# A change to a kernel

A Trainium2 kernel in Tile for eight cores. Each change is traced through the code before it is run; then its result is given, and at the end why.

## The inputs

From the reference program:

~~~python
D_MODEL = 2048
BATCH = 1
SEQ = 256
DEPTH = 2
N_MIXERS = 2
BLOCK = 128
A_HEADS = 32
A_KV_HEADS = 4
A_HEAD_DIM = 64
A_GROUP = A_HEADS // A_KV_HEADS
WINDOW = 128
A_QKV_DIM = (A_HEADS + 2 * A_KV_HEADS) * A_HEAD_DIM
B_HEADS = 16
B_HEAD_DIM = 64
B_V_DIM = 2 * B_HEAD_DIM
B_QKV_DIM = B_HEADS * (2 * B_HEAD_DIM + 2 * B_HEAD_DIM + B_V_DIM)
P_HEADS = 8
N_KEYS = 128
N_EXPERTS = N_KEYS * N_KEYS
P_TOPK = 16
P_KEY_DIM = 256
P_HALF = P_KEY_DIM // 2
P_CHUNK = 128
LN_EPS = 1e-5
NEG = -1e30
ALPHA = (2.0 * DEPTH) ** 0.25
BETA = (8.0 * DEPTH) ** -0.25
N_A_LAYERS = (DEPTH + 1) // 2
N_B_LAYERS = DEPTH // 2
kernel_name = "hybrid_swa_sink_diffattn_peer_deepnorm"
_drawn_inputs = setup_float32
def setup_float32(seed: int = 0) -> dict:
    key = jax.random.key(0)
    ks = jax.random.split(key, 20)
    f32 = jnp.float32
    D = D_MODEL
    nrm = lambda k, shape, scale: jax.random.normal(k, shape, f32) * scale
    return {
        'x': nrm(ks[0], (BATCH, SEQ, D), 1.0),
        'a_w_qkv': nrm(ks[1], (N_A_LAYERS, D, A_QKV_DIM), D ** -0.5),
        'a_sinks': nrm(ks[2], (N_A_LAYERS, A_HEADS), 0.5),
        'a_w_o': nrm(ks[3], (N_A_LAYERS, A_HEADS * A_HEAD_DIM, D), BETA * (A_HEADS * A_HEAD_DIM) ** -0.5),
        'b_w_qkv': nrm(ks[4], (N_B_LAYERS, D, B_QKV_DIM), D ** -0.5),
        'b_lambda_q1': nrm(ks[5], (N_B_LAYERS, B_HEAD_DIM), 0.1),
        'b_lambda_k1': nrm(ks[6], (N_B_LAYERS, B_HEAD_DIM), 0.1),
        'b_lambda_q2': nrm(ks[7], (N_B_LAYERS, B_HEAD_DIM), 0.1),
        'b_lambda_k2': nrm(ks[8], (N_B_LAYERS, B_HEAD_DIM), 0.1),
        'b_subln_g': 1.0 + nrm(ks[9], (N_B_LAYERS, B_V_DIM), 0.02),
        'b_w_o': nrm(ks[10], (N_B_LAYERS, B_HEADS * B_V_DIM, D), BETA * (B_HEADS * B_V_DIM) ** -0.5),
        'ln1_g': 1.0 + nrm(ks[11], (DEPTH, D), 0.02),
        'ln1_b': nrm(ks[12], (DEPTH, D), 0.02),
        'ln2_g': 1.0 + nrm(ks[13], (DEPTH, D), 0.02),
        'ln2_b': nrm(ks[14], (DEPTH, D), 0.02),
        'peer_w_q': nrm(ks[15], (DEPTH, D, P_HEADS * P_KEY_DIM), D ** -0.5),
        'peer_subkeys': nrm(ks[16], (DEPTH, P_HEADS, 2, N_KEYS, P_HALF), P_HALF ** -0.5),
        'peer_u': nrm(ks[17], (DEPTH, N_EXPERTS, D), D ** -0.5),
        'peer_v': nrm(ks[18], (DEPTH, N_EXPERTS, D), BETA * P_HEADS ** -0.5),
    }
def setup_float32(seed=0):
    import zlib
    import numpy as np
    out = dict(_drawn_inputs(seed))
    spreads = {}
    factors = {'a_sinks': 3.848,
     'b_lambda_q1': 8.0,
     'b_lambda_q2': 3.446,
     'b_lambda_k2': 4.894,
     'b_subln_g': 7.927}
    for name, (base, spread) in spreads.items():
        noise = np.random.default_rng([zlib.crc32(name.encode()), seed]).standard_normal(out[name].shape)
        drawn = base * np.exp(spread * noise) if base else spread * noise
        out[name] = __import__('jax').numpy.asarray(drawn.astype(out[name].dtype))
    for name, factor in factors.items():
        out[name] = (out[name] * factor).astype(out[name].dtype)
    return out
def setup_inputs():
    return {k: jnp.asarray(v).astype(jnp.bfloat16) for k, v in setup_float32(0).items()}
~~~

## The kernel

This version passes the check below. Parts that the changes do not touch are left out, as marked.

~~~python
import math
import ml_dtypes
import numpy as np
import concourse.bass as bass
import concourse.tile as tile
from concourse import mybir
F32 = mybir.dt.float32
BF = mybir.dt.bfloat16
U32 = mybir.dt.uint32
ALU = mybir.AluOpType
ACT = mybir.ActivationFunctionType
AX = mybir.AxisListType
# ... lines 13 to 17 left out
def input_shard_spec():
    return {
# ... lines 20 to 22 left out
        "peer_w_q": (None, None, ALL),
# ... lines 24 to 29 left out
def kernel(tc: tile.TileContext, ins: dict, outs: list) -> None:
    K(tc, ins, outs).run()
class K:
    def __init__(self, tc, ins, outs):
        self.tc, self.ins, self.out = tc, ins, outs[0]
        self.nc = tc.nc
        self.loads = []
    def run(self):
        tc = self.tc
# ... lines 39 to 45 stand in the diff
            tc.sbuf_pool(name="sml", bufs=2) as self.sml,
            tc.psum_pool(name="vac", bufs=2) as self.vacp,
            tc.psum_pool(name="acc", bufs=3) as self.accp,
            tc.psum_pool(name="tpp", bufs=1) as self.tpp,
            tc.psum_pool(name="tpu", bufs=2) as self.tpup,
        ):
            with tc.manual_schedule(engines={mybir.EngineType.PE}):
                self.body()
    def acc(self):
        return self.accp.tile([128, 512], F32, name="acc")
    def vac(self):
# ... lines 57 to 71 stand in the diff
        c = mybir.DependencyClass.Sync if sync else mybir.DependencyClass.NoSync
        self.tc.add_manual_dep(inst.ins, prev.ins.name, mybir.DependencyInfo(c, mybir.DependencyReason.DATA))
    def stream(self):
        self.nstream = (getattr(self, "nstream", -1) + 1) % 3
# ... lines 76 to 134 stand in the diff
        un = self.load_u(1, 0, 16)
# ... lines 136 to 144 stand in the diff
        gap(2.5)
        x0 = next(n0)
        gap(4.5)
        for _ in self.qkv1(0, x0):
            pass
        s0 = diff(0)
# ... lines 151 to 193 stand in the diff
        next(n1)
        g0 = self.build_g(l0)
        gap(0.5)
        next(g0)
        gap(1.5)
        xT[1] = next(n1)
        gap(3)
        act, gr = self.ffn_in(1, xT, g0, act)
        self.drain(self.v0)
# ... lines 203 to 216 stand in the diff
    def ffn_in(self, l, xT, g0=None, act=None):
# ... lines 218 to 229 stand in the diff
        r1 = self.route(xT[1])
        next(r1)
        gap(0.5)
        l1 = next(r1)
        self.push(self.a_gen(1, xT[1], act))
        if g0 is None:
            gap(6)
            g0 = self.build_g(l0)
            next(g0)
            gap(5)
            gr[0] = next(g0)
        self.v0 = self.push(self.v_gen(0, act, gr[0], l))
        gap(5 if l == 0 else 11)
        g1 = self.build_g(l1)
        next(g1)
        gap(5)
        gr[1] = next(g1)
        return act, gr
    def consts(self):
        nc, cst = self.nc, self.cst
        ins = self.ins
        sl = np.concatenate([slopes(32).reshape(8, 4), slopes(16).reshape(8, 2)], axis=1).astype(np.float32)
        slt = nc.inline_tensor(np.ascontiguousarray(sl), "slopes")
        slope = cst.tile([128, 6], F32, name="slope")
        nc.sync.dma_start(out=slope[:], in_=slt[bass.ds(self.pid, 1), :].to_broadcast([128, 6]))
        dd = self.bt("rec", [128, 3, 256], F32)
        nc.gpsimd.iota(
            dd[:, 2], pattern=[[1, 256]], base=-128, channel_multiplier=-1, allow_small_or_imprecise_dtypes=True
        )
        nc.gpsimd.affine_select(
            out=dd[:, 1], in_=dd[:, 2], compare_op=ALU.is_ge, fill=NEG, base=128, pattern=[[-1, 256]], channel_multiplier=1
        )
# ... lines 262 to 268 stand in the diff
            hi, lo = (self.biasA[:, p, h % 2, h // 2, :] if h < 4 else self.biasB[:, p, h - 4, :] for p in range(2))
            nc.vector.tensor_scalar(out=hi, in0=src, scalar1=slope[:, h : h + 1], scalar2=None, op0=ALU.mult)
            nc.vector.scalar_tensor_tensor(
                out=lo, in0=src, scalar=slope[:, h : h + 1], in1=hi, op0=ALU.mult, op1=ALU.subtract
            )
        sk_b = cst.tile([128, 4], BF, name="sinkb")
        nc.gpsimd.dma_start(out=sk_b[:], in_=ins["a_sinks"][0:1, :].to_broadcast([128, 4]))
        self.sink = cst.tile([128, 2, 2], F32, name="sink")
        nc.vector.tensor_copy(out=self.sink[:], in_=sk_b[:].rearrange("p (j s) -> p s j", j=2))
        self.nsink = cst.tile([128, 2, 2], F32, name="nsink")
        nc.vector.tensor_scalar(out=self.nsink[:], in0=self.sink[:], scalar1=-1.0, scalar2=None, op0=ALU.mult)
    def consts1(self):
        nc, cst = self.nc, self.cst
        ins = self.ins
        blk = np.kron(np.eye(16), np.ones((8, 8))).astype(np.float32) / 2048.0
        self.blk = cst.tile([128, 128], F32, name="blk")
        nc.gpsimd.dma_start(out=self.blk[:], in_=nc.inline_tensor(blk, "blk")[:, :])
        sel = np.tile(np.eye(8), (1, 16)).astype(ml_dtypes.bfloat16)
        self.sel = cst.tile([8, 128], BF, name="sel")
        nc.gpsimd.dma_start(out=self.sel[:], in_=nc.inline_tensor(sel, "sel")[:, :])
        self.iota16 = cst.tile([128, 16], F32, name="iota16")
# ... lines 290 to 292 left out
        self.iota = cst.tile([128, 128, 16], BF, name="iota")
# ... lines 294 to 296 left out
        self.eps = cst.tile([128, 1], F32, name="eps")
        nc.vector.memset(self.eps[:], EPS)
    def consts2(self):
        nc, cst = self.nc, self.cst
        ins = self.ins
        lam = self.att.tile([128, 4, 64], BF, name="pd")
        for i, n in enumerate(["b_lambda_q1", "b_lambda_k1", "b_lambda_q2", "b_lambda_k2"]):
            nc.gpsimd.dma_start(out=lam[:, i, :], in_=ins[n][0:1, :].to_broadcast([128, 64]))
        lprod = self.att.tile([128, 2, 64], F32, name="pT", bufs=2)
        for c in range(2):
            nc.vector.tensor_tensor(out=lprod[:, c, :], in0=lam[:, 2 * c, :], in1=lam[:, 2 * c + 1, :], op=ALU.mult)
        ls = cst.tile([128, 2], F32, name="ls")
        nc.vector.reduce_sum(out=ls[:], in_=lprod[:], axis=AX.X)
        le = cst.tile([128, 2], F32, name="le")
        nc.scalar.activation(le[:], ls[:], ACT.Exp)
        self.lam_init = 0.8 - 0.6 * math.exp(-0.3)
        self.neglam = cst.tile([128, 1], F32, name="neglam")
        nc.vector.tensor_tensor(out=self.neglam[:], in0=le[:, 1:2], in1=le[:, 0:1], op=ALU.subtract)
        nc.vector.tensor_scalar(out=self.neglam[:], in0=self.neglam[:], scalar1=-self.lam_init, scalar2=None, op0=ALU.add)
        gb = cst.tile([128, 128], BF, name="gb")
        nc.gpsimd.dma_start(out=gb[:], in_=ins["b_subln_g"][0:1, :].to_broadcast([128, 128]))
        self.subg = cst.tile([128, 128], F32, name="subg")
        nc.vector.tensor_scalar(out=self.subg[:], in0=gb[:], scalar1=1.0 - self.lam_init, scalar2=None, op0=ALU.mult)
    def start(self):
        nc = self.nc
        self.table(None)
# ... lines 323 to 343 stand in the diff
        xr = x[0].rearrange("t (q n) -> (t q) n", q=8)
        for t in range(2):
            xob = self.med.tile([128, 256], BF, name="xb")
            nc.sync.dma_start(out=xob[:], in_=xr[bass.ds(self.pid * 128 + t * 1024, 128), :])
            self.xown[t] = self.med.tile([128, 256], F32, name="xo", bufs=4)
            nc.vector.tensor_copy(out=self.xown[t][:], in_=xob[:])
# ... lines 350 to 372 stand in the diff
        self.wo = []
        for j in range(2):
            w = self.wt([128, 2048])
            self.load(w[:], src[:, j, :])
            self.wo.append(w)
    def load_mid(self, l):
        nc, ins = self.nc, self.ins
        eng = nc.sync if l else nc.gpsimd
        self.ln_prev = getattr(self, "ln", None)
        gq = self.att.tile([8, 4, 256], BF, name="gq")
        for i, n in enumerate(("ln1_g", "ln1_b", "ln2_g", "ln2_b")):
# ... lines 384 to 390 stand in the diff
            nc.scalar.copy(out=lnv[:, 2 * h : 2 * h + 2, :].rearrange("q i n -> q (i n)"), in_=ps[:])
        self.ln = {n: lnv[:, i, :] for i, n in enumerate(("ln1_g", "ln1_b", "ln2_g", "ln2_b"))}
# ... lines 393 to 409 stand in the diff
        for i in range(lo, hi):
            t = self.ust.tile([128, 2048], BF, name="un")
            self.load(t[:], self.ins["peer_u"][l, i * 128 : (i + 1) * 128, :])
            un.append(t)
        return un
    def u_gen(self, l, un):
# ... lines 416 to 437 stand in the diff
        for h in range(2):
            for ip in range(8):
                v = self.wt([128, 2, 1024])
                self.load(
                    v[:],
                    self.ins["peer_v"][l, ip * 256 : (ip + 1) * 256, h * 1024 : (h + 1) * 1024].rearrange(
                        "(i p) n -> p i n", p=128
                    ),
                )
                self.v[l, ip, h] = v
    def projT(self, xT, wl, lo, ps):
        nc = self.nc
# ... lines 450 to 484 stand in the diff
        kn = 128 * nk
        ko = 256 - kn
        qT, kT, vv = self.qT[b], self.kT, self.vv
        oT = att.tile([128, 2, 128], BF, name="oT", bufs=2)
        pr = att.tile([128, 2, 2, 256], BF, name="pr", bufs=2)
# ... lines 490 to 496 stand in the diff
                nc.tensor.matmul(
                    pv, lhsT=self.ident[:], rhs=self.biasA[:, p, s, :, ko : ko + kn], start=p == 0, stop=False
                )
            for j in range(2):
                for k in range(nk):
                    nc.tensor.matmul(
                        ps[:, j * 256 + k * 128 : j * 256 + (k + 1) * 128],
                        lhsT=qT[s * 64 : s * 64 + 64, j, :],
                        rhs=kT[k][s * 64 : s * 64 + 64, :],
# ... lines 506 to 532 left out
        pT = att.tile([128, 2, 2, 2, 128], BF, name="pT", bufs=2)
        po = self.acc()
        for k in range(nk):
            p = self.tp()
            for s in range(2):
                for j in range(2):
                    nc.tensor.transpose(p[:, s * 2 + j, :], pr[:, s, j, k * 128 : (k + 1) * 128], self.ident[:])
            nc.vector.tensor_copy(out=pT[:, k], in_=p[:, 0:4, :].rearrange("p (s j) q -> p s j q", s=2))
        yield
        for s in range(2):
            for k in range(nk):
                nc.tensor.matmul(
                    po[s * 64 : s * 64 + 64, 0:256].rearrange("p (j q) -> p j q", j=2),
                    lhsT=vv[k][:],
                    rhs=pT[:, k, s],
                    start=k == 0,
                    stop=k == nk - 1,
                )
        nc.scalar.copy(out=oT[:], in_=po[:, 0:256].rearrange("p (j q) -> p j q", j=2))
        yield oT
    def qkv1(self, b, xT):
        nc, att = self.nc, self.att
# ... lines 555 to 570 stand in the diff
            nc.tensor.transpose(p[:, h, :], vT[:, h, :], self.ident[:])
        vv = att.tile([128, 2, 128], BF, name=f"vB{b}")
        nc.vector.tensor_copy(out=vv[:], in_=p[:, 0:2, :])
        self.qT[b], self.kT[b], self.vv[b] = qT, kT, vv
    def diff(self, b):
        nc, att, sml = self.nc, self.att, self.sml
        qT, kT, vv = self.qT[b], self.kT, self.vv
        nk = b + 1
        kn = 128 * nk
        ko = 256 - kn
        oT = att.tile([128, 2, 128], BF, name="oT", bufs=2)
        pr = att.tile([128, 2, 2, 256], BF, name="pr", bufs=2)
        nm = sml.tile([128, 2, 2], F32, name="nm")
        pss = []
        for c in range(2):
            ps = self.acc()
            pss.append(ps)
            pv = ps[:].rearrange("p (j k) -> p j k", j=2)[:, :, 0:kn]
            for p in range(2):
                nc.tensor.matmul(pv, lhsT=self.ident[:], rhs=self.biasB[:, p, :, ko : ko + kn], start=p == 0, stop=False)
            for h in range(2):
                for k in range(nk):
                    nc.tensor.matmul(
                        ps[:, h * 256 + k * 128 : h * 256 + (k + 1) * 128],
                        lhsT=qT[c * 64 : c * 64 + 64, h, :],
                        rhs=kT[k][c * 64 : c * 64 + 64, h, :],
# ... lines 597 to 614 left out
        pd = att.tile([128, 2, 256], BF, name="pd")
# ... lines 616 to 627 left out
        p = self.tp()
        for h in range(2):
            for k in range(nk):
                nc.tensor.transpose(p[:, h * 2 + k, :], pd[:, h, k * 128 : (k + 1) * 128], self.ident[:])
        pT = att.tile([128, 2, 2, 128], BF, name="pT", bufs=2)
# ... lines 633 to 636 left out
        po = self.acc()
        for h in range(2):
            for k in range(nk):
                nc.tensor.matmul(
                    po[:, h * 128 : (h + 1) * 128], lhsT=pT[:, h, k, :], rhs=vv[k][:, h, :], start=k == 0, stop=k == nk - 1
                )
        ss = sml.tile([128, 2], F32, name="ss")
        junk = att.tile([128, 128], BF, name="junk")
        ob = att.tile([128, 2, 128], BF, name="ob")
# ... lines 646 to 652 left out
                scalar=ss[:, h : h + 1],
                in1=self.subg[:],
                op0=ALU.mult,
                op1=ALU.mult,
            )
        yield
        p = self.tp()
        for h in range(2):
# ... lines 661 to 670 stand in the diff
            for j in range(2):
                nc.tensor.matmul(
                    ps[:], lhsT=oT[:, j, :], rhs=self.wo[j][:, q * 512 : (q + 1) * 512], start=j == 0, stop=j == 1
                )
            (nc.vector.tensor_copy if q % 2 else nc.scalar.copy)(
                out=part[:, 2 * q : 2 * q + 2, :].rearrange("p q n -> p (q n)"), in_=ps[:]
            )
        return part
    def reduce_scatter(self, part):
        tc = self.tc
        rec = self.bt("rec", [128, 8, 256])
        with tc.collective(replica_groups=RG, shared_outs=[rec[:]], sems=1, stream=self.stream()) as cc:
            inc = cc.remote_dma_broadcast_einops(
                rec[:], part[:], remote_sem=cc.sems[0], rearrange="R (S a) b c -> S (a b) R c"
            )
            cc.wait_inc(cc.sems[0], inc, acquire=[rec[:]])
        return rec
    def norm(self, b, rec, nm, ln, last_ln=False, pre=False):
        nc, sml = self.nc, self.sml
        xres = self.xown[b]
# ... lines 691 to 697 stand in the diff
            nc.vector.scalar_tensor_tensor(
                out=y[:], in0=xres[:], scalar=ALPHA, in1=ps, op0=ALU.mult, op1=ALU.add, accum_out=st[:, 0:1]
            )
            junk = self.med.tile([128, 256], BF, name="lnj", bufs=1)
            last = nc.scalar.activation(junk[:], y[:], ACT.Square, accum_out=st[:, 1:2])
        yield
        p2 = pst[:, 256:258]
        nc.tensor.matmul(p2, lhsT=self.blk[:], rhs=st[:], start=True, stop=True)
        with self.tc.high_priority(offset=400):
            ms = sml.tile([128, 2], F32, name="ms")
            nc.vector.tensor_copy(out=ms[:], in_=p2)
            var = sml.tile([128, 1], F32, name="var")
            nc.vector.scalar_tensor_tensor(
                out=var[:], in0=ms[:, 0:1], scalar=ms[:, 0:1], in1=ms[:, 1:2], op0=ALU.mult, op1=ALU.subtract
            )
            nc.vector.scalar_tensor_tensor(
                out=y[:], in0=y[:], scalar=ms[:, 0:1], in1=ln[nm + "_g"], op0=ALU.subtract, op1=ALU.mult
            )
            self.rsq(var[:], last if pre else None, -1.0)
            xb = self.med.tile([128, 256], BF, name="xb")
            nc.vector.scalar_tensor_tensor(
                out=xb[:], in0=y[:], scalar=var[:, 0:1], in1=ln[nm + "_b"], op0=ALU.mult, op1=ALU.add
            )
        xo = None
        if not last_ln:
            xo = self.med.tile([128, 256], F32, name="xo", bufs=4)
            nc.vector.scalar_tensor_tensor(
                out=xo[:], in0=y[:], scalar=var[:, 0:1], in1=ln[nm + "_b"], op0=ALU.mult, op1=ALU.add
            )
        self.xown[b], self.xb = xo, xb
        yield
        yield self.gather_xT(xb)
    def table(self, last):
        pre = self.nc.scalar.preload_act_table_set("natural_log_exp_and_others")
        if last is not None:
            self.after(pre, last, False)
        return pre
    def rsq(self, ap, last, scale):
        nc = self.nc
        ln = nc.scalar.activation(ap, ap, ACT.Ln, scale=scale, bias=self.eps[:, 0:1])
        if last is not None:
            pre = self.table(last)
            self.after(ln, pre, False)
        nc.scalar.activation(ap, ap, ACT.Exp, scale=-0.5)
    def gather_xT(self, xb):
# ... lines 743 to 749 stand in the diff
            src = p[:, k, :].rearrange("p (a q) -> p q a", q=8)
            (nc.vector.tensor_copy if k else nc.scalar.copy)(out=mv[:, k], in_=src)
        xT = self.bt("xT", [128, 8, 16, 16])
        flat = xT[:].rearrange("p r c t -> p r (c t)")
        with tc.collective(replica_groups=RG, shared_outs=[flat], sems=1, stream=self.stream()) as cc:
            inc = cc.remote_dma_broadcast_einops(
                flat, mine[:].rearrange("p c t -> p (c t)"), remote_sem=cc.sems[0], repeat="R p f -> S p R f"
            )
            cc.wait_inc(cc.sems[0], inc, acquire=[flat])
        return xT
    def route(self, xT):
        nc, tc, sml, med, att = self.nc, self.tc, self.sml, self.med, self.att
        qT = att.tile([128, 2, 128], BF, name="pqT", bufs=2)
        ps = self.acc()
        for c in range(2):
# ... lines 765 to 771 stand in the diff
        for c in range(2):
            nc.tensor.matmul(ps[:, c * 128 : (c + 1) * 128], lhsT=qT[:, c, :], rhs=self.skT[:, c, :], start=True, stop=True)
        nc.scalar.copy(out=rt[:, 0], in_=ps[:, 0:256])
        val = med.tile([128, 2, 16], F32, name="val")
        idx = med.tile([128, 2, 16], U32, name="idx")
        for c in range(2):
            self.top16(sc[:, c], scr[:, c], val[:, c], idx[:, c])
        idf = med.tile([128, 2, 16], BF, name="idf")
# ... lines 780 to 782 left out
        nc.vector.tensor_tensor(
            out=rt[:, 2].rearrange("p (a b) -> p a b", a=16),
# ... lines 785 to 788 left out
        self.top16(rt[:, 2], rt[:, 3], best[:], pos[:])
# ... lines 790 to 800 left out
        oh = att.tile([128, 2, 16, 16], BF, name="pd")
# ... lines 802 to 822 left out
    def build_g(self, lrec):
        nc, tc, med = self.nc, self.tc, self.med
        lk = med.tile([128, 3, 16], BF, name="lk")
        p = self.tp()
        for k in range(3):
            nc.tensor.transpose(
                p[:, 0, k * 16 : k * 16 + 16],
                lrec[:].rearrange("a r (j k) -> a (r j) k", k=3)[:, :, k],
                self.ident[0:16, 0:16],
            )
        nc.vector.tensor_copy(out=lk[:].rearrange("p k t -> p (k t)"), in_=p[:, 0, 0:48])
        A = self.bt("A", [128, 128, 16], bufs=1)
        B = self.bt("B", [128, 128, 16], bufs=1)
# ... lines 836 to 838 left out
        nc.vector.tensor_tensor(
            out=A[:], in0=lk[:, 0].unsqueeze(1).to_broadcast([128, 128, 16]), in1=self.iota[:], op=ALU.is_equal
        )
        nc.vector.tensor_tensor(out=A[:], in0=A[:], in1=lk[:, 2].unsqueeze(1).to_broadcast([128, 128, 16]), op=ALU.mult)
        yield
        gs = self.bt("part", [128, 8, 256])
        gv = gs[:].rearrange("p s (i t) -> p (s i) t", i=16)
        for g in range(4):
            if g:
                self.gap(0.5)
            ps = self.acc()
            for k in range(4):
                t = g * 4 + k
                nc.tensor.matmul(ps[:, k * 128 : (k + 1) * 128], lhsT=B[:, :, t], rhs=A[:, :, t], start=True, stop=True)
            (nc.vector.tensor_copy if g % 2 else nc.scalar.copy)(
                out=gv[:, :, g * 4 : (g + 1) * 4].rearrange("p i t -> p t i"), in_=ps[:].rearrange("p (t i) -> p t i", t=4)
            )
        gr = self.bt("rec", [128, 8, 256])
        with tc.collective(replica_groups=RG, shared_outs=[gr[:]], sems=1, stream=self.stream()) as cc:
            inc = cc.remote_dma_broadcast_einops(gr[:], gs[:], remote_sem=cc.sems[0], rearrange="R p S c -> S p R c")
            cc.wait_inc(cc.sems[0], inc, acquire=[gr[:]])
        yield gr
    def a_gen(self, b, xT, out):
        nc = self.nc
        act = out[b] = self.bt("act", [128, 16, 128])
        ut = self.ut
        for i in range(0, 16, 4):
            ps = self.vac()
            for k in range(4):
# ... lines 868 to 878 stand in the diff
            yield 1.06
    def v_gen(self, b, acts, gr, l):
        nc = self.nc
        act = acts[b]
        grv = gr[:].rearrange("p r (i a) -> p i r a", i=16)
        for i in range(0, 16, 4):
            av = act[:, i : i + 4].rearrange("p i (r a) -> p i r a", r=8)
            nc.vector.tensor_tensor(out=av, in0=av, in1=grv[:, i : i + 4], op=ALU.mult)
        part = self.part[b] = self.bt("part", [128, 8, 256])
        for q in range(4):
            ps = self.vac()
# ... lines 890 to 899 left out
            (nc.vector.tensor_copy if q % 2 else nc.scalar.copy)(
                out=part[:, 2 * q : 2 * q + 2, :].rearrange("p q n -> p (q n)"), in_=ps[:]
            )
            yield 1.05
    def top16(self, src, scr, val, idx):
        nc = self.nc
        nc.vector.max(out=val[:, 0:8], in_=src)
        nc.vector.max_index(out=idx[:, 0:8], in_max=val[:, 0:8], in_values=src)
        nc.vector.match_replace(out=scr, in_to_replace=val[:, 0:8], in_values=src, imm_value=-3.0e38)
        nc.vector.max(out=val[:, 8:16], in_=scr)
        nc.vector.max_index(out=idx[:, 8:16], in_max=val[:, 8:16], in_values=scr)
    def finish(self, b, xb):
        nc, tc = self.nc, self.tc
        ev = self.bt("xT", [128, 8, 256])
        with tc.collective(replica_groups=RG, shared_outs=[ev[:]], sems=1, stream=self.stream()) as cc:
            inc = cc.remote_dma_broadcast_einops(ev[:], xb[:], remote_sem=cc.sems[0], repeat="R p f -> S p R f")
# ... lines 916 to 918 left out
~~~

## The check

Each version is built for the chip and then run in the instruction-level simulator with its race detector on. The run must end, and the outputs must be finite and agree with the reference within bounds. A version can fail by a data race, a semaphore race, a deadlock, NaN or inf, wrong values, a read of memory that it has not written, or a refusal by the build. The simulator fills memory that was never written with NaN and refuses most reads of bytes that still belong to an earlier tile. Tile gives a tile its slot at its first write; tiles of one tag take their slots in the order in which the code first writes them, while other ready work may be reordered; a deadlock over slots is found when the kernel is built.

## Change 1, to the kernel above

~~~diff
--- before.py
+++ after.py
@@ -39,7 +39,7 @@
         with (
             tc.sbuf_pool(name="cst", bufs=1) as self.cst,
             tc.sbuf_pool(name="wp", bufs=23) as self.wp,
-            tc.sbuf_pool(name="ust", bufs=4) as self.ust,
+            tc.sbuf_pool(name="ust", bufs=6) as self.ust,
             tc.sbuf_pool(name="blk", bufs=2) as self.blkp,
             tc.sbuf_pool(name="med", bufs=2) as self.med,
             tc.sbuf_pool(name="att", bufs=1) as self.att,
@@ -57,15 +57,13 @@
         return self.vacp.tile([128, 512], F32, name="vac")
     def tp(self):
         return self.tpp.tile([128, 8, 128], BF, name="tp")
-    def tpu(self):
-        return self.tpup.tile([128, 8, 128], BF, name="tpu")
     def bt(self, tag, shape, dt=BF, bufs=2):
         return self.blkp.tile(shape, dt, name=tag, bufs=bufs)
     def wt(self, shape):
         return self.wp.tile(shape, BF, name="w")
     def load(self, out, in_):
         i = self.nc.sync.dma_start(out=out, in_=in_)
-        if len(self.loads) >= 2:
+        if len(self.loads) >= 10:
             self.after(i, self.loads[-2])
         self.loads.append(i)
     def after(self, inst, prev, sync=True):
@@ -76,59 +74,72 @@
         return self.nstream
     def gap(self, us):
         while us > 0 and self.queue:
+            kind, gen = self.queue[0]
+            if kind == "u" and len(self.queue) > 1 and self.queue[1][0] == "a" and len(self.ut) > self.apos:
+                self.turn = not self.turn
+                if self.turn:
+                    us -= next(self.queue[1][1])
+                    continue
             try:
-                us -= next(self.queue[0])
+                us -= next(gen)
             except StopIteration:
                 self.queue.pop(0)
     def drain(self, gen):
-        while gen in self.queue:
+        while any(g is gen for _, g in self.queue):
             self.gap(0.01)
-    def push(self, gen):
-        self.queue.append(gen)
+    def push(self, gen, kind=""):
+        if kind == "a":
+            self.apos = 0
+        self.queue.append((kind, gen))
         return gen
     def body(self):
+        self.queue, self.part, self.turn, self.apos, self.udve = [], {}, False, 0, True
+        self.qT, self.kT, self.vv = {}, {}, {}
+        gap, swa, diff = self.gap, self.swa, self.diff
+        self.start()
         self.pid = self.nc.sync.partition_id()
-        self.queue, self.part = [], {}
-        self.qT, self.kT, self.vv, self.qinst = {}, {}, {}, {}
-        gap, swa, diff = self.gap, self.swa, self.diff
-        xT = self.start()
+        self.consts()
         self.load_attn(0)
-        self.consts()
         self.load_own()
-        un = self.load_u(0, 0, 16)
-        u0 = self.push(self.u_gen(0, un))
+        un = self.load_u(0, 0, 11)
+        self.load_wq(0)
+        un += self.load_u(0, 11, 16)
         self.consts1()
-        for b in range(2):
-            self.qkv0(b, xT[b])
-        s0, s1 = swa(0), swa(1)
+        xT, rec = {}, {}
+        self.qkv0(0, self.x_T(0))
+        s0 = swa(0)
+        next(s0)
+        self.qkv0(1, self.x_T(1))
+        s1 = swa(1)
+        self.push(self.u_gen(0, un), "u")
         next(s0)
         next(s1)
+        o = next(s0)
+        gap(0.5)
+        rec[0] = self.reduce_scatter(self.wo_proj(o))
+        self.load_mid(0)
         self.consts2()
-        gap(3)
-        next(s0)
+        n0, n1 = (self.norm(b, rec, "ln1", self.ln) for b in range(2))
+        gap(1.6)
+        next(n0)
+        next(s1)
         gap(0.5)
-        next(s1)
-        part = self.wo_proj(s0)
-        rec, ln, xT = {}, {}, {}
-        rec[0] = self.reduce_scatter(part)
-        part = self.wo_proj(s1)
-        rec[1] = self.reduce_scatter(part)
+        next(n0)
+        o = next(s1)
         gap(1)
-        self.load_mid(0)
-        gap(0.5)
-        n0, n1 = (self.norm(b, rec[b], "ln1", self.ln) for b in range(2))
-        next(n0)
-        gap(1)
-        next(n0)
+        xT[0] = next(n0)
+        rec[1] = self.reduce_scatter(self.wo_proj(o))
+        gap(2)
+        act = {}
+        self.push(self.a_gen(0, xT[0], act), "a")
         gap(1)
         next(n1)
-        gap(0.5)
-        xT[0] = next(n0)
+        gap(1)
         next(n1)
-        gap(2)
+        gap(1.5)
         xT[1] = next(n1)
-        self.drain(u0)
-        act, gr = self.ffn_in(0, xT)
+        self.udve = False
+        act, gr = self.ffn_in(0, xT, None, act)
         self.load_attn(1)
         self.load_mid(1)
         self.load_wq(1)
@@ -136,9 +147,9 @@
         self.drain(self.v0)
         rec[0] = self.reduce_scatter(self.part[0])
         v1 = self.push(self.v_gen(1, act, gr[1], 0))
-        self.push(self.u_gen(1, un))
+        self.push(self.u_gen(1, un), "u")
         gap(6)
-        n0 = self.norm(0, rec[0], "ln2", self.ln_prev, pre=True)
+        n0 = self.norm(0, rec, "ln2", self.ln_prev, pre=True)
         next(n0)
         gap(1)
         next(n0)
@@ -151,43 +162,46 @@
         next(s0)
         self.drain(v1)
         rec[1] = self.reduce_scatter(self.part[1])
-        gap(2)
+        gap(1)
         next(s0)
         gap(1)
         next(s0)
         gap(1)
-        n1 = self.norm(1, rec[1], "ln2", self.ln_prev)
+        n1 = self.norm(1, rec, "ln2", self.ln_prev)
+        next(n1)
+        gap(0.6)
         next(n1)
         gap(0.5)
-        part = self.wo_proj(s0)
-        next(n1)
-        gap(1)
+        o = next(s0)
+        gap(0.6)
         x1 = next(n1)
-        rec[0] = self.reduce_scatter(part)
-        gap(4)
-        n0 = self.norm(0, rec[0], "ln1", self.ln)
+        rec[0] = self.reduce_scatter(self.wo_proj(o))
+        gap(3)
+        n0 = self.norm(0, rec, "ln1", self.ln)
         next(n0)
         g = self.qkv1(1, x1)
         next(g)
         next(n0)
+        next(g)
+        xT[0] = next(n0)
         for _ in g:
             pass
         s1 = diff(1)
-        xT[0] = next(n0)
         next(s1)
         act = {}
-        self.push(self.a_gen(0, xT[0], act))
-        gap(3.5)
-        next(s1)
-        gap(1)
+        self.push(self.a_gen(0, xT[0], act), "a")
+        gap(4)
         next(s1)
         gap(1)
         r0 = self.route(xT[0])
         next(r0)
-        part = self.wo_proj(s1)
+        next(s1)
         l0 = next(r0)
-        rec[1] = self.reduce_scatter(part)
-        n1 = self.norm(1, rec[1], "ln1", self.ln, pre=True)
+        gap(2)
+        o = next(s1)
+        gap(0.6)
+        rec[1] = self.reduce_scatter(self.wo_proj(o))
+        n1 = self.norm(1, rec, "ln1", self.ln, pre=True)
         gap(4.5)
         next(n1)
         gap(1)
@@ -203,14 +217,14 @@
         rec[0] = self.reduce_scatter(self.part[0])
         v1 = self.push(self.v_gen(1, act, gr[1], 1))
         gap(6)
-        n0 = self.norm(0, rec[0], "ln2", self.ln, True, True)
+        n0 = self.norm(0, rec, "ln2", self.ln, True, True)
         next(n0)
         gap(1)
         next(n0)
         self.finish(0, self.xb)
         self.drain(v1)
         rec[1] = self.reduce_scatter(self.part[1])
-        n1 = self.norm(1, rec[1], "ln2", self.ln, True)
+        n1 = self.norm(1, rec, "ln2", self.ln, True)
         next(n1)
         next(n1)
         self.finish(1, self.xb)
@@ -218,12 +232,10 @@
         gap = self.gap
         gr = {}
         if g0 is None:
-            act = {}
             r0 = self.route(xT[0])
             next(r0)
             gap(0.5)
             l0 = next(r0)
-            self.push(self.a_gen(0, xT[0], act))
             gap(4)
         else:
             gr[0] = next(g0)
@@ -262,7 +274,7 @@
         nc.gpsimd.affine_select(
             out=dd[:, 0], in_=dd[:, 1], compare_op=ALU.is_gt, fill=NEG, base=0, pattern=[[1, 256]], channel_multiplier=-1
         )
-        self.biasA = cst.tile([128, 2, 2, 2, 256], BF, name="biasA")
+        self.biasA = self.bt("A", [128, 2, 2, 2, 256], bufs=1)
         self.biasB = cst.tile([128, 2, 2, 256], BF, name="biasB")
         for h in range(6):
             src = dd[:, 0] if h < 4 else dd[:, 1]
@@ -323,21 +335,28 @@
         eye = np.eye(128, dtype=ml_dtypes.bfloat16)
         self.ident = self.cst.tile([128, 128], BF, name="ident")
         nc.sync.dma_start(out=self.ident[:], in_=nc.inline_tensor(eye, "eye")[:, :])
-        x = self.ins["x"]
-        xT = {}
-        xn = {}
-        for t in range(2):
-            xn[t] = self.bt("act", [128, 2048])
-            self.load(xn[t][:], x[0, t * 128 : (t + 1) * 128, :])
-        for t in range(2):
-            xT[t] = self.bt("xT", [128, 16, 128])
-            for g in range(2):
-                p = self.tpu()
-                for i in range(8):
-                    dc = g * 8 + i
-                    nc.tensor.transpose(p[:, i, :], xn[t][:, dc * 128 : (dc + 1) * 128], self.ident[:])
-                (nc.vector.tensor_copy if g else nc.scalar.copy)(out=xT[t][:, g * 8 : (g + 1) * 8, :], in_=p[:])
+        self.identf = self.cst.tile([128, 128], F32, name="identf")
+        nc.vector.tensor_copy(out=self.identf[:], in_=self.ident[:])
+        self.xn = {}
+        self.load_x(0)
+    def load_x(self, t):
+        self.xn[t] = self.bt("act", [128, 2048])
+        self.load(self.xn[t][:], self.ins["x"][0, t * 128 : (t + 1) * 128, :])
+    def x_T(self, t):
+        xT = self.bt("xT", [128, 8, 128, 2])
+        for g in range(2):
+            p = self.pairs(self.xn[t], g)
+            (self.nc.vector.tensor_copy if g else self.nc.scalar.copy)(out=self.fp(xT[:, g * 4 : (g + 1) * 4]), in_=p[:])
         return xT
+    def fp(self, ap):
+        return ap.rearrange("p c t k -> p (c t k)").bitcast(F32)
+    def pairs(self, t, g):
+        p = self.tpup.tile([128, 512], F32, name="tpu")
+        src = t[:].bitcast(F32)
+        for i in range(4):
+            c = g * 4 + i
+            self.nc.tensor.transpose(p[:, i * 128 : (i + 1) * 128], src[:, c * 128 : (c + 1) * 128], self.identf[:])
+        return p
     def load_own(self):
         nc, x = self.nc, self.ins["x"]
         self.xown = {}
@@ -350,23 +369,25 @@
     def load_attn(self, l):
         pid = self.pid
         if l == 0:
-            src = self.ins["a_w_qkv"][0].rearrange("(c p) n -> p c n", p=128)
+            src = self.ins["a_w_qkv"][0].rearrange("(c p k) n -> p c k n", p=128, k=2)
             kv = pid // 2
-            self.wkv = self.wt([128, 16, 128])
-            self.load(self.wkv[:, :, 0:64], src[:, :, bass.ds(kv * 64 + 2048, 64)])
-            self.load(self.wkv[:, :, 64:128], src[:, :, bass.ds(kv * 64 + 2304, 64)])
+            self.wkv = self.wt([128, 2, 8, 128])
+            for k in range(2):
+                self.load(self.wkv[:, k, :, 0:64], src[:, :, k, bass.ds(kv * 64 + 2048, 64)])
+                self.load(self.wkv[:, k, :, 64:128], src[:, :, k, bass.ds(kv * 64 + 2304, 64)])
             self.wqk = []
             for i in range(2):
                 w = self.wt([128, 8, 256])
-                self.load(w[:], src[:, i * 8 : i * 8 + 8, bass.ds(pid * 256, 256)])
+                self.load(w[:], src[:, :, i, bass.ds(pid * 256, 256)])
                 self.wqk.append(w)
+            self.load_x(1)
         else:
-            src = self.ins["b_w_qkv"][0].rearrange("(c p) n -> p c n", p=128)
+            src = self.ins["b_w_qkv"][0].rearrange("(c p k) n -> p c k n", p=128, k=2)
             self.wqk = []
             for k in range(3):
                 for i in range(2):
                     w = self.wt([128, 8, 256])
-                    self.load(w[:], src[:, i * 8 : i * 8 + 8, bass.ds(pid * 256 + k * 2048, 256)])
+                    self.load(w[:], src[:, :, i, bass.ds(pid * 256 + k * 2048, 256)])
                     self.wqk.append(w)
         nm = "a_w_o" if l == 0 else "b_w_o"
         src = self.ins[nm][0].rearrange("(j p) n -> p j n", p=128)
@@ -384,7 +405,7 @@
             eng.dma_start(out=gq[:, i, :], in_=ins[n][l].rearrange("(q n) -> q n", q=8))
         lnv = self.med.tile([128, 4, 256], BF, name="lnv")
         for h in range(2):
-            ps = self.vac()
+            ps = self.acc()
             nc.tensor.matmul(
                 ps[:], lhsT=self.sel[:], rhs=gq[:, 2 * h : 2 * h + 2, :].rearrange("q i n -> q (i n)"), start=True, stop=True
             )
@@ -393,17 +414,17 @@
         sk = self.med.tile([128, 2, 128], BF, name="sk")
         eng.dma_start(out=sk[:], in_=ins["peer_subkeys"][l, 0].rearrange("c k d -> k c d"))
         self.skT = self.med.tile([128, 2, 128], BF, name="skT")
-        p = self.tpu()
+        p = self.tpup.tile([128, 8, 128], BF, name="tpu")
         for c in range(2):
             nc.tensor.transpose(p[:, c, :], sk[:, c, :], self.ident[:])
         nc.vector.tensor_copy(out=self.skT[:], in_=p[:, 0:2, :])
     def load_wq(self, l):
         nc, ins = self.nc, self.ins
-        src = ins["peer_w_q"][l].rearrange("(c p) n -> p c n", p=128)
+        src = ins["peer_w_q"][l].rearrange("(c p k) n -> p c k n", p=128, k=2)
         self.wq = []
         for i in range(2):
             w = self.wt([128, 8, 256])
-            nc.sync.dma_start(out=w[:], in_=src[:, i * 8 : i * 8 + 8, :])
+            self.load(w[:], src[:, :, i, :])
             self.wq.append(w)
     def load_u(self, l, lo, hi):
         un = []
@@ -416,22 +437,18 @@
         nc = self.nc
         self.ut = ut = []
         for i in range(16):
-            t, u = un[i], self.wt([128, 16, 128])
+            t, u = un[i], self.wt([128, 8, 128, 2])
             for g in range(2):
-                p = self.tpu()
-                for k in range(8):
-                    dc = g * 8 + k
-                    nc.tensor.transpose(p[:, k, :], t[:, dc * 128 : (dc + 1) * 128], self.ident[:])
+                p = self.pairs(t, g)
                 with self.tc.high_priority(offset=-60):
-                    nc.vector.tensor_copy(out=u[:, g * 8 : g * 8 + 5, :], in_=p[:, 0:5])
-                    nc.scalar.copy(out=u[:, g * 8 + 5 : g * 8 + 8, :], in_=p[:, 5:8])
+                    (nc.vector.tensor_copy if g and self.udve else nc.scalar.copy)(
+                        out=self.fp(u[:, g * 4 : (g + 1) * 4]), in_=p[:]
+                    )
                 if g == 0:
                     yield 0.53
             ut.append(u)
             if i == 15:
                 self.load_v(l)
-            if i == 3 and l == 0:
-                self.load_wq(0)
             yield 0.53
     def load_v(self, l):
         self.v = getattr(self, "v", {})
@@ -450,35 +467,33 @@
         o = ps.rearrange("p (r a) -> p r a", r=8)
         for dc in range(16):
             nc.tensor.matmul(
-                o, lhsT=wl[dc // 8][:, dc % 8, lo : lo + 128], rhs=self.rhs(xT, dc), start=dc == 0, stop=dc == 15
+                o, lhsT=wl[dc % 2][:, dc // 2, lo : lo + 128], rhs=self.rhs(xT, dc), start=dc == 0, stop=dc == 15
             )
     def rhs(self, xT, dc):
-        if len(xT.shape) == 3:
-            return xT[:, dc, :].rearrange("p (r a) -> p r a", r=8)
+        if xT.shape[3] == 2:
+            return xT[:, dc // 2, :, dc % 2].rearrange("p (r a) -> p r a", r=8)
         return xT[:, :, dc, :]
     def qkv0(self, b, xT):
         nc, att = self.nc, self.att
         ps = self.acc()
         o = ps[:, 0:128].rearrange("p (r a) -> p r a", r=8)
         for dc in range(16):
-            nc.tensor.matmul(o, lhsT=self.wkv[:, dc, :], rhs=self.rhs(xT, dc), start=dc == 0, stop=dc == 15)
+            nc.tensor.matmul(o, lhsT=self.wkv[:, dc % 2, dc // 2, :], rhs=self.rhs(xT, dc), start=dc == 0, stop=dc == 15)
         kT = att.tile([128, 128], BF, name=f"kT{b}")
         nc.vector.tensor_copy(out=kT[0:64], in_=ps[0:64, 0:128])
         nc.vector.tensor_copy(out=kT[64:128], in_=ps[0:64, 0:128])
         vT = att.tile([128, 128], BF, name="vT", bufs=2)
         nc.scalar.copy(out=vT[64:128], in_=ps[64:128, 0:128])
-        p = self.tp()
-        nc.tensor.transpose(p[:, 0, 0:64], vT[64:128], self.ident[64:128, 64:128])
-        vv = att.tile([128, 64], BF, name=f"v{b}")
-        nc.vector.tensor_copy(out=vv[:], in_=p[:, 0, 0:64])
-        self.kT[b], self.vv[b] = kT, vv
         ps = self.acc()
         qT = att.tile([128, 2, 128], BF, name=f"qT{b}")
         for j in range(2):
             self.projT(xT, self.wqk, j * 128, ps[:, j * 128 : (j + 1) * 128])
         nc.scalar.mul(out=qT[:].rearrange("p j t -> p (j t)"), in_=ps[:, 0:256], mul=0.125)
-        self.qT = getattr(self, "qT", {})
-        self.qT[b] = qT
+        p = self.tp()
+        nc.tensor.transpose(p[:, 0, 0:64], vT[64:128], self.ident[64:128, 64:128])
+        vv = att.tile([128, 64], BF, name=f"v{b}")
+        nc.vector.tensor_copy(out=vv[:], in_=p[:, 0, 0:64])
+        self.qT[b], self.kT[b], self.vv[b] = qT, kT, vv
     def swa(self, b):
         nc, att, sml = self.nc, self.att, self.sml
         nk = b + 1
@@ -490,7 +505,7 @@
         nm = sml.tile([128, 2, 2], F32, name="nm")
         pss = []
         for s in range(2):
-            ps = self.vac() if b else self.acc()
+            ps = self.vac()
             pss.append(ps)
             pv = ps[:].rearrange("p (j k) -> p j k", j=2)[:, :, 0:kn]
             for p in range(2):
@@ -555,16 +570,16 @@
         qT = att.tile([128, 2, 128], BF, name=f"qT{b}")
         kT = att.tile([128, 2, 128], BF, name=f"kT{b}")
         vT = att.tile([128, 2, 128], BF, name="vTB", bufs=2)
-        for k, dst in enumerate((qT, kT, vT)):
+        for k, dst in ((0, qT), (2, vT), (1, kT)):
             ps = self.acc()
             for h in range(2):
                 self.projT(xT, self.wqk[2 * k : 2 * k + 2], h * 128, ps[:, h * 128 : (h + 1) * 128])
             d = dst[:].rearrange("p h t -> p (h t)")
             if k == 0:
-                self.qinst[b] = nc.scalar.mul(out=d, in_=ps[:, 0:256], mul=0.125)
+                nc.scalar.mul(out=d, in_=ps[:, 0:256], mul=0.125)
             else:
                 (nc.vector.tensor_copy if k == 1 else nc.scalar.copy)(out=d, in_=ps[:, 0:256])
-            if k < 2:
+            if k != 1:
                 yield
         p = self.tp()
         for h in range(2):
@@ -661,10 +676,8 @@
             nc.tensor.transpose(p[:, h, :], ob[:, h, :], self.ident[:])
         nc.vector.tensor_copy(out=oT[:], in_=p[:, 0:2, :])
         yield oT
-    def wo_proj(self, gen):
+    def wo_proj(self, oT):
         nc = self.nc
-        oT = next(gen)
-        self.gap(0.6)
         part = self.bt("part", [128, 8, 256])
         for q in range(4):
             ps = self.acc()
@@ -691,7 +704,7 @@
         pst = self.acc()
         ps = pst[:, 0:256]
         for r in range(8):
-            nc.tensor.matmul(ps, lhsT=self.ident[:], rhs=rec[:, r, :], start=r == 0, stop=r == 7)
+            nc.tensor.matmul(ps, lhsT=self.ident[:], rhs=rec[b][:, r, :], start=r == 0, stop=r == 7)
         with self.tc.high_priority(offset=400):
             y = self.med.tile([128, 256], F32, name="y")
             st = sml.tile([128, 2], F32, name="st")
@@ -743,7 +756,7 @@
         nc, tc = self.nc, self.tc
         p = self.tp()
         for k in range(2):
-            nc.tensor.transpose(p[:, k, :], xb[:, k * 128 : (k + 1) * 128], self.ident[:])
+            nc.tensor.transpose(p[:, k, :], xb[:].rearrange("p (d k) -> p d k", k=2)[:, :, k], self.ident[:])
         mine = self.med.tile([128, 16, 16], BF, name="mine")
         mv = mine[:].rearrange("p (q k) a -> p k q a", q=8)
         for k in range(2):
@@ -765,7 +778,7 @@
             self.projT(xT, self.wq, c * 128, ps[:, c * 128 : (c + 1) * 128])
         nc.scalar.copy(out=qT[:].rearrange("p c t -> p (c t)"), in_=ps[:, 0:256])
         yield
-        rt = att.tile([128, 4, 256], F32, name="ssb", bufs=2)
+        rt = att.tile([128, 4, 256], F32, name="ssb")
         sc = rt[:, 0].rearrange("p (c k) -> p c k", c=2)
         scr = rt[:, 1].rearrange("p (c k) -> p c k", c=2)
         ps = self.acc()
@@ -868,11 +881,12 @@
                 for dc in range(16):
                     nc.tensor.matmul(
                         ps[:, k * 128 : (k + 1) * 128].rearrange("p (r a) -> p r a", r=8),
-                        lhsT=ut[i + k][:, dc, :],
+                        lhsT=ut[i + k][:, dc // 2, :, dc % 2],
                         rhs=self.rhs(xT, dc),
                         start=dc == 0,
                         stop=dc == 15,
                     )
+                self.apos = i + k + 1
                 if k < 3:
                     yield 1.06
             nc.scalar.activation(act[:, i : i + 4].rearrange("p i t -> p (i t)"), ps[:], ACT.Gelu)
~~~

### Trace

**1. The hunks in order.**
- Pool `ust` goes from 4 to 6 bufs (4096 B each).
- `tpu()` is removed, and the load chain starts at ten loads.
- `gap`, `drain` and `push` handle (kind, gen) pairs, with `turn` and `apos`.
- `body` is reordered for both layers, and `qinst` is dropped.
- `norm` takes the `rec` dict; `ffn_in` receives `act`.
- `biasA` moves from `cst` to tag `A`.
- `start`, `x_T`, `pairs` and `fp` transpose bf16 pairs as F32, with a new `identf`.
- `load_attn` and `load_wq` use `(c p k)`; `load_mid` uses `acc`.
- `u_gen`, `projT`, `rhs`, `qkv0`, `a_gen` and `gather_xT` follow the pair layout.
- `swa` scores use `vac` only; `qkv1` runs q, v, k; `wo_proj` takes `oT`; `rt` gets one slot.

**2. Space.** Per partition: `ust` +8192, `identf` +512, `biasA` −4096 (it fits the 4096 B `A` slot), `ssb` −4096. Net is +512 B. The total cannot be formed, because tiles are left out. PSUM stays at vac 2, acc 3, tpp 1, tpu 2 = 8 banks, and a `[128, 512]` F32 tile is exactly 2 KiB.

**3. Pair transpose.** Are the operands legal? `src = t[:].bitcast(F32)` is [128, 1024]; chunk c = g*4+i covers 128 words, c = 0..7. Output F32, input F32 and `identf` F32 agree. The Trainium skill's PSUM page says a transpose writes the input dtype uncast. Each evacuation moves F32 to F32, so it is a 4-byte copy. A word is finite when its upper bf16 is finite. `identf` is written by `nc.vector.tensor_copy` in `start`, before any `pairs`. Legal.

**4. Which feature lands where?** Word c*128+p holds features 256c+2p+k, k = 0,1. So `u[p, c, t, k]` is feature 256c+2p+k. Weights `"(c p k) n -> p c k n"` give the same index; tile i holds k = i, and `wl[dc % 2][:, dc // 2]` reads c = dc//2, k = dc%2. First trip dc=0: (0,0); dc=7: (3,1); dc=15: (7,1). `wkv[:, dc % 2, dc // 2, :]` matches its load `[:, k, :, ...]`.

For the gathered `xT`, row t*8+q of `xb` holds 256q+n. The transpose picks n = 2d+k, and `"p (q k) a -> p k q a"` stores it at dc = 2q+k: feature 256q+2d+k. The same mapping. `rhs` tells the layouts apart by `shape[3]`, 2 against 16. No mismatch.

**5. Generator counts.** `swa` has two printed yields, and the old body took three values, so one is hidden. The new body takes s0: three, s1: three, and `o` is the third each time. `diff` was advanced four times; the new s0 and s1 are each advanced four, the fourth into `o`. `norm` gives three; layer 0 n0 and n1 take three each. `rec[1]` is assigned before the first `next(n1)`, and `rec[b]` is read only there. `qkv1` yields after k=0 and k=2; the `for` loop finishes it before `diff(1)`.

**6. Can `a_gen` read `ut[i]` too early, or raise in `gap`?** At `push(..., "a")` the u steps done are 1 (0.5), 4 (1.6), 1 (0.5), 2 (1), 4 (2) = 12, so `ut` holds 6. The guard `len(self.ut) > self.apos` protects `ut[apos]`. Middle: in `gap(5)` after `next(g0)`, u24 gives 12 tiles with `apos` 12; the guard is false and u25, u26 run before a13. Last: at `apos` 16 the guard is false, so the unguarded `next` never meets StopIteration. `a_gen(1)` is pushed without a kind, so `apos` is not reset. In layer 1 `self.ut` might be stale, but u(1) starts at the end of `self.drain(v1)`, before `a` is pushed.

**7. Does `wq` deadlock with `un`?** `wq1` waits for `un10` through `loads[-2]`. With six slots `un10` needs `un4` released, which is u step 10. PE order has 12 u steps before `route(xT[0])`. `un11` needs `un5`, step 12. No cycle. The first ten unchained loads are x0, four wkv, two wqk, x1 and two wo, all on fresh slots.

**8. The 23 `w` slots, layer 0.** Five attention, two wq and sixteen u make 23. The sixteen v take attention, wq and then u slots; the last come from `a_gen(1)`, which precedes `v_gen(0)` in the queue. Must `load_v` be traced before `load_attn(1)`? Continuing step 6: u27..u29 run inside `build_g`, and u30..u32 in the following `gap(5)`. That `gap` lies in `ffn_in`, so the v tiles come first.

**9. The `w` slots, layer 1.** Eight attention, two wq and sixteen u make 26, three too many. u13..u15 need `wqk` slots, freed by `qkv1(1)`. Do u13's steps come before it on PE? After `drain(v1)`: about 1 step, then gaps 1, 1, 1, 0.6, 0.5, 0.6, 3 give 2+2+2+2+1+2+6 = 17. About 18 steps, u0..u8. The number before the drain depends on `v_gen` yields left out, but the gaps up to it are unchanged. The old gaps after it sum to about 21 steps before `qkv1(1)`, so this order asks for less. The chained `wq` loads wait for v tiles freed by v1, ahead of u(1) on PE.

**10. Tag `A`.** `build_g` first writes `A` after `biasA` is released; its last reader is the first stage of `swa(1)`, earlier on PE. `biasA` is written in `consts`, before `swa(0)`; `self.pid` is set before `consts` uses it.

**11. PSUM holds and single slots.** `swa(1)` scores need both `vac` tiles back from `swa(0)`. The left-out softmax reads them, and the `pr` transposes follow in code before `next(s1)`; no later printed line reads those banks. `norm` holds one `acc` across stages; between come `swa` transposes or one `qkv1` projection, within three. `rt` has one slot: both routes run one after the other. Tag `pd` is shared by `diff` and `oh`: `l0 = next(r0)` follows the third `next(s1)`. The printed `po` matmuls come after the `pd` transposes and before the yield that ends that stage, so the readers are issued first.

**12. Removed names.** `tpu()` has no printed caller left. `qinst` has no printed reader; left-out lines cannot settle it. `udve` is set at the top of `body`. `load_mid(0)` needs `sel`, written in `consts1` earlier. `consts2` uses `pT` with bufs=2, between the two `swa` users.

**13. Weighing.** No printed line leads to a fault. The riskiest new access is the interleaved read `ut[i + k][:, dc // 2, :, dc % 2]`; the guard `len(self.ut) > self.apos` closes it. What remains is the unseen space total and the slot order of layer 1, whose count came out looser than before. The forecast is a pass.

Verdict before the run: it passes the check (chance of passing: 83 in 100).

### Result

The version deadlocked.

~~~text
concourse.bass_interp.DeadlockException: Deadlock detected!
Tile tpu_521 (needed by I-522, InstMatmult from kernel.py::358) is waiting for a slot of tag 'tpu' (without tag= or offset=, a tile's tag is its name) of pool 'tpu' (bufs=2); all of that tag's slots are held by tpu_447, tpu_514.
Tile un_205 (needed by I-206, InstDMACopy from kernel.py::65) is waiting for a slot of tag 'un' (without tag= or offset=, a tile's tag is its name) of pool 'ust' (bufs=6); all of that tag's slots are held by un_193, un_195, un_197, un_199, un_201, un_203.
If the tiles on a line above must be live at the same time, raise bufs= for their tag or give some of them another tag.
Core 0, ins I-208, InstDMACopy from kernel.py::65 deadlocked waiting for instruction I-206, InstDMACopy from kernel.py::65 to start in instruction I-208
Core 0, ins I-210, InstDMACopy from kernel.py::65 deadlocked waiting for instruction I-206, InstDMACopy from kernel.py::65 to complete in instruction I-210
Core 0, ins I-218, InstDMACopy from kernel.py::65 deadlocked waiting for instruction I-212, InstDMACopy from kernels/tile_own_46bdc
~~~

## Trying a fix

Counting from the code, `tpu_447` and `tpu_514` are likely the two halves of u0 and `tpu_521` the first half of u1, written by I-522. Their release needs the evacuations into u0's `w` tile. Tag `w` keeps first writes in code order, and `self.load_wq(0)` now precedes `u_gen`, so u0 waits for both `wq` loads. Those are chained behind the eleven `un` loads through `loads[-2]`: they wait for `un9` and `un10`. Six slots hold un1 to un6; `un_205`, then un7, needs un1, whose transposes need `tpu_521`: a cycle. I-208 and I-210 queue behind I-206; the line of I-218 is cut. The set-off is `un = self.load_u(0, 0, 11)` before `load_wq(0)`. A repair must issue `wq` before any `un` load that awaits u work: after six. Layer 1 already loads `wq` before every `un`.

~~~diff
--- before.py
+++ after.py
@@ -102,7 +102,7 @@
         self.load_attn(0)
         self.load_own()
-        un = self.load_u(0, 0, 11)
+        un = self.load_u(0, 0, 6)
         self.load_wq(0)
-        un += self.load_u(0, 11, 16)
+        un += self.load_u(0, 6, 16)
         self.consts1()
         xT, rec = {}, {}
~~~

Six `un` loads fill six fresh slots, and both `wq` loads follow into fresh `w` slots, so u0 can be evacuated without any u step having run. Then un6 to un15 each need only an earlier pair of u steps. Tile counts and space stay as they were. What weighs against a pass is what the deadlock hid: the `w` slots of layer 1 and the single `rt` slot. These look sound, so a pass is likelier than not. Chance of passing: 76 in 100.

The patched version passed the check.

The run confirms that issuing both `wq` loads after six `un` loads cures the fault for the check; it was not run on a chip. Five more `un` loads than before the patch now follow `wq`, ten in all. For I-210 the message names a wait for the completion of I-206, which comes through `self.loads[-2]`. "A repair must" is too strong: loading `wq` after enough `u` tiles would also do, and so would seven `un` loads before `wq`, because un6 needs only the transposes of un0, which fit the two `tpu` slots without an evacuation. That un_193 is un1 is inferred.

## Why change 1 failed

The deciding rule is the check's: tiles of one tag are first written in code order, so a free `w` slot does not let `u` go before `wq`. Before the change `if i == 3 and l == 0:` put `wq` after four `u` tiles, which protected only those four. The later ones were protected because its plain `nc.sync.dma_start` stood outside the chain, so it could be ordered ahead of waiting `un` loads.

On a chip. The build stops while the instructions are being ordered, so no program exists and nothing reaches a chip.

The trace in hindsight. Step 7 went wrong. It closed with "PE order has 12 u steps before `route(xT[0])`. … No cycle." It assumed those steps could run while `wq` was still unloaded, and did not ask where their copies go. It also followed only `un10`; the first `wq` load waits for `un9`.

Step 8 counted "Five attention, two wq and sixteen u make 23". The sum is right, but it did not ask in which order the tiles are first written. Step 11, on PSUM holds, covered `vac` and `acc` and left out `tpu`. The claim of step 13 that no printed line leads to a fault rests on these steps and is false.

Some counts were also off, without effect on the result. The gaps after the push of `a` add u13 and u14, so 14 u steps precede `route(xT[0])`, not 12. In step 6 `apos` is 11, not 12, when u24 gives the twelfth tile; u27 then still runs in that `gap(5)`, not inside `build_g` as step 8 says.

To carry over. When a load is moved earlier or joined to a dependency chain, list the first writes of its tag in code order, and check that nothing the chain waits for needs a later tile of that same tag, even while slots are free.
